# A change to a kernel

A Trainium2 kernel in raw Bass. Each change is traced through the code before it is run; then its result is given, and at the end why.

## The inputs

From the reference program:

~~~python
D_MODEL = 1024
BATCH = 1
SEQ = 1024
DEPTH = 1
MEM_LEN = 256
D_MIX = D_MODEL
GLA_WIDTH = D_MIX // 2
GLA_HEADS = 4
GLA_DV = GLA_WIDTH // GLA_HEADS
GLA_DK = GLA_DV // 2
GLA_KEY_WIDTH = GLA_HEADS * GLA_DK
GATE_RANK = 16
GATE_TAU = 16.0
CHUNK = 64
CONV_WIDTH = D_MIX - GLA_WIDTH
CONV_KERNEL = 31
IN_SIZES = (GLA_KEY_WIDTH, GLA_KEY_WIDTH, GLA_WIDTH, GLA_WIDTH, GATE_RANK, GATE_RANK, 2 * CONV_WIDTH)
IN_WIDTH = sum(IN_SIZES)
XATTN_HEADS = 4
XATTN_DH = D_MODEL // XATTN_HEADS
N_EXPERTS = 32
TOP_K = 4
D_FF_EXPERT = D_MODEL
SWIGLU_ALPHA = 1.702
SWIGLU_LIMIT = 7.0
MOE_BLOCK = 128
RMS_EPS = 1e-6
LN_EPS = 1e-5
kernel_name = "hybrid_gla_conformer_moe_encoder"
_drawn_inputs = setup_inputs
def setup_inputs(seed: int = 0) -> dict:
    key = jax.random.key(seed)
    ks = jax.random.split(key, 32)
    f32 = jnp.float32
    nrm = lambda k, shape, s: jax.random.normal(k, shape, f32) * s
    L = DEPTH
    return {
        "x": nrm(ks[0], (BATCH, SEQ, D_MODEL), 1.0),
        "mem": nrm(ks[1], (BATCH, MEM_LEN, D_MODEL), 1.0),
        "norm_mix_g": 1.0 + nrm(ks[2], (L, D_MODEL), 0.02),
        "w_in": nrm(ks[3], (L, D_MODEL, IN_WIDTH), D_MODEL ** -0.5),
        "gate_w2_fwd": nrm(ks[4], (L, GATE_RANK, GLA_KEY_WIDTH), GATE_RANK ** -0.5),
        "gate_b_fwd": nrm(ks[5], (L, GLA_KEY_WIDTH), 0.1),
        "gate_w2_bwd": nrm(ks[6], (L, GATE_RANK, GLA_KEY_WIDTH), GATE_RANK ** -0.5),
        "gate_b_bwd": nrm(ks[7], (L, GLA_KEY_WIDTH), 0.1),
        "gla_norm_g": 1.0 + nrm(ks[8], (L, GLA_DV), 0.02),
        "conv_w": nrm(ks[9], (L, CONV_KERNEL, CONV_WIDTH), CONV_KERNEL ** -0.5),
        "conv_b": nrm(ks[10], (L, CONV_WIDTH), 0.02),
        "conv_ln_g": 1.0 + nrm(ks[11], (L, CONV_WIDTH), 0.02),
        "conv_ln_b": nrm(ks[12], (L, CONV_WIDTH), 0.02),
        "w_out": nrm(ks[13], (L, D_MIX, D_MODEL), D_MIX ** -0.5),
        "norm_xattn_g": 1.0 + nrm(ks[14], (L, D_MODEL), 0.02),
        "norm_mem_g": 1.0 + nrm(ks[15], (L, D_MODEL), 0.02),
        "xattn_wq": nrm(ks[16], (L, D_MODEL, D_MODEL), D_MODEL ** -0.5),
        "xattn_wk": nrm(ks[17], (L, D_MODEL, D_MODEL), D_MODEL ** -0.5),
        "xattn_wv": nrm(ks[18], (L, D_MODEL, D_MODEL), D_MODEL ** -0.5),
        "xattn_wo": nrm(ks[19], (L, D_MODEL, D_MODEL), D_MODEL ** -0.5),
        "norm_ffn_g": 1.0 + nrm(ks[20], (L, D_MODEL), 0.02),
        "router_w": nrm(ks[21], (L, D_MODEL, N_EXPERTS), D_MODEL ** -0.5),
        "router_b": nrm(ks[22], (L, N_EXPERTS), 0.01),
        "exp_w_up": nrm(ks[23], (L, N_EXPERTS, D_MODEL, 2 * D_FF_EXPERT), D_MODEL ** -0.5),
        "exp_b_up": nrm(ks[24], (L, N_EXPERTS, 2 * D_FF_EXPERT), 0.02),
        "exp_w_down": nrm(ks[25], (L, N_EXPERTS, D_FF_EXPERT, D_MODEL), D_FF_EXPERT ** -0.5),
        "exp_b_down": nrm(ks[26], (L, N_EXPERTS, D_MODEL), 0.02),
        "final_norm_g": 1.0 + nrm(ks[27], (D_MODEL,), 0.02),
    }
def setup_inputs(seed=0):
    import zlib
    import numpy as np
    out = dict(_drawn_inputs(seed))
    spreads = {}
    factors = {'norm_xattn_g': 4.807,
     'norm_mem_g': 3.534,
     'exp_b_up': 5.799,
     'exp_b_down': 17.812,
     'final_norm_g': 9.719,
     'norm_ffn_g': 3.727,
     'router_b': 6.42}
    for name, (base, spread) in spreads.items():
        noise = np.random.default_rng([zlib.crc32(name.encode()), seed]).standard_normal(out[name].shape)
        drawn = base * np.exp(spread * noise) if base else spread * noise
        out[name] = __import__('jax').numpy.asarray(drawn.astype(out[name].dtype))
    for name, factor in factors.items():
        out[name] = (out[name] * factor).astype(out[name].dtype)
    return out
~~~

## The kernel

This version passes the check below. Parts that the changes do not touch are left out, as marked.

~~~python
from contextlib import ExitStack
import concourse.bass as bass
from concourse import mybir
F = mybir.dt.float32
FR = mybir.dt.float32r
BF = mybir.dt.bfloat16
I32 = mybir.dt.int32
U32 = mybir.dt.uint32
U8 = mybir.dt.uint8
ALU = mybir.AluOpType
ACT = mybir.ActivationFunctionType
X = mybir.AxisListType.X
P = 128
S = 1024
D = 1024
KT = D // P
TT = S // P
MT = 2
GH, GDV, GDK = 4, 128, 64
GK = GH * GDK
GW = GH * GDV
CW_ = 512
CT = CW_ // P
TAPS = 31
PAD = TAPS // 2
RANK = 16
TAU = 16.0
XH = 4
XDH = D // XH
# ... lines 30 to 38 left out
TAIL = P // 2
# ... lines 40 to 45 left out
LEVELS = [64, 32, 16, 8, 4, 2, 1]
KIB = 1024
BASE = 16512
def build(nc, A):
    with ExitStack() as ctx:
        def sb(name, shape, dt, kib):
            return nc.alloc_sbuf_tensor_at(name, shape, dt, offset=BASE + int(kib * KIB))
        def sem(name):
            return ctx.enter_context(nc.semaphore(name))
        arena = ctx.enter_context(nc.sbuf_tensor("arena", [P, 212800], U8))
        assert arena is not None
        PS = ctx.enter_context(nc.psum_tensor("PS", [P, 8, 512], F))
        NR = 4
        ring = sb("ring", [P, NR, KT, 256], F, 0)
        xH = sb("xH", [P, KT, S], FR, 32)
        xL = [sb("xL0", [P, 6, S], FR, 149), sb("xL1", [P, 2, S], FR, 181)]
        wiH = [sb(f"wiH{i}", [P, KT, 256], FR, 16 + 8 * i) for i in range(2)]
        wiL = sb("wiL", [P, 2, KT, 256], FR, 0)
        gmb = sb("gmb", [P, D], F, 141)
        o_gla = sb("o_gla", [P, TT, GW], F, 32)
# ... lines 66 to 72 stand in the diff
        kT = sb("kT", [P, 2, S], F, 72)
        v_tm = sb("v_tm", [P, TT, GW], F, 80)
        r_tm = sb("r_tm", [P, TT, GW], F, 96)
        UW = S + 2 * PAD
        u_pad = sb("u_pad", [P, CT, UW], F, 112)
        qxT = sb("qxT", [P, KT, S], F, 149)
        mT = sb("mT", [P, KT, MT * P], F, 173)
        sig = sb("sig", [P, S], F, 129)
        sig_glu = [sig, sb("sig1", [P, S], F, 96)]
        yT = sb("yT", [P, CT, S], F, 133)
# ... lines 83 to 90 stand in the diff
        yL = sb("yL", [P, CT, S], FR, 133)
        wuH = [sb(f"wuH{i}", [P, KT, 256], FR, 120 - 24 * i) for i in range(2)]
# ... lines 93 to 102 left out
        ringL = sb("ringL", [P, NR, KT, 256], FR, 0)
        oxH = sb("oxH", [P, KT, S], FR, 32)
        oxL = sb("oxL", [P, KT, S], FR, 149)
        woH = [sb(f"woH{i}", [P, KT, 256], FR, 96 + 16 * i) for i in range(2)]
        woL = [sb(f"woL{i}", [P, KT, 256], FR, 104 + 16 * i) for i in range(2)]
# ... lines 108 to 114 stand in the diff
        ngb = sb("ngb", [P, GDV], F, 202.25)
# ... lines 116 to 123 stand in the diff
        iot = sb("iot", [P, P], F, 206)
        h3T = sb("h3T", [P, 2, KT, P], F, 96)
# ... lines 126 to 194 left out
        s_const = sem("constants_built")
        s_mask = sem("masks_built")
# ... lines 197 to 203 left out
            norms[n] = {k: sem(f"norm_{n}_{k}") for k in
                        ("stats_by_scalar", "stats_by_vector", "scaled", "turned") + ("drained",) * (n != "z")}
# ... lines 206 to 212 stand in the diff
        s_z, s_zabs, s_zln, s_zmin, s_la, s_scan, s_tot, s_rb, s_dec = (
            sem(n) for n in ("gate_product", "gate_abs", "gate_softplus", "gate_min", "log_decay", "scanned",
                             "totals", "suffix_ready", "window_decay"))
        s_sub, s_ex, s_kq, s_gram, s_sel = (
            sem(n) for n in ("exponent_ready", "decay_ready", "decayed_kq", "gram_product", "scores_selected"))
        s_ket, s_kev, s_U, s_st, s_st0, s_op, s_oe = (
# ... lines 219 to 223 left out
        s_dhi, s_dlp, s_dlv, s_wil = (sem(n) for n in ("dense_hi", "dense_lo_by_pool", "dense_lo_by_vector", "w_in_lo"))
        s_yh, s_yl, s_al = (sem(n) for n in ("y_hi", "y_lo", "a_lo"))
        s_sr, s_osq = sem("r_sigmoid"), sem("o_squares")
# ... lines 227 to 234 left out
        s_gx, s_rk, s_rg, s_oh, s_tm, s_gdt, s_gde, s_bd, s_bdr = (
            sem(n) for n in ("gate_exp", "rank_product", "r_gated", "row_onehot", "token_map_product",
                             "gates_turned", "gates_turned_out", "bias_down_product", "bias_down_added"))
# ... lines 238 to 265 left out
        N_IN, g_out = 11, 19
        SPLIT_BEFORE_TAP = ({7: 5, 15: 6, 23: 7}, {0: 8, 8: 9, 16: 10})
        slot_of = [g % 2 if g < N_IN else g % NR for g in range(len(chunks))]
# ... lines 269 to 272 left out
        def normalised(n):
            h, t = n // TT, n % TT
# ... lines 275 to 280 stand in the diff
            return PS[:, n % 8, 0:width]
# ... lines 282 to 293 left out
        def _(sp):
            sp.dma_start(mem_tm[:], mem_in).then_inc(norms["m"]["loaded"], 16)
            for i in range(4):
                sp.dma_start(xres[:, 2 * i:2 * i + 2, :], x_in[:, 2 * i:2 * i + 2, :]).then_inc(s_xld[i], 16)
            for g, (w, c0) in enumerate(chunks):
                if 2 <= g < N_IN + NR:
                    last = used[min(g, N_IN + 1) - 2]
# ... lines 301 to 306 stand in the diff
                    sp.wait_ge(s_const, 1)
                    fresh_rows = acc_dram[S:S + 2 * P, :].rearrange("(p b) (r c) -> p (b r) c", p=P, c=P)
                    sp.dma_start(fresh_rows, ones[:].unsqueeze(1).broadcast_to(
                        [P, fresh_rows.shape[1], P])).then_inc(s_xre, 16)
                    sp.wait_ge(s_oe, 2 * 16)
                    sp.dma_start(xres[:], x_in).then_inc(s_xre, 16)
# ... lines 313 to 360 left out
            sp.wait_ge(s_out, 16 * TT)
        @block.gpsimd
        def _(pool):
            nc.gpsimd.memset(ones[:], 1.0).then_inc(s_const, 1)
            nc.gpsimd.memset(W2[:], 0.0).then_inc(s_w2z, 1)
            pool.wait_ge(s_const, 1)
            nc.gpsimd.affine_select(out=ident[:], in_=ones[:], compare_op=ALU.is_equal, fill=0.0, base=0,
# ... lines 368 to 382 stand in the diff
                nc.gpsimd.tensor_tensor(ringL[:, slot], ring[:, slot], wuH[c % 2][:].bitcast(F), ALU.subtract
# ... lines 384 to 459 left out
        def _(act):
# ... lines 461 to 470 left out
            def norm_stats(n, src, tiles):
                N = norms[n]
# ... lines 473 to 494 left out
            def drain_memory(groups):
                for n in groups:
                    d = drain("mem", n)
                    dst = kx[:, n, :] if n < 8 else vx[:, n % 2, 256 * ((n - 8) // 2):256 * ((n - 8) // 2 + 1)]
                    nc.scalar.copy(dst, PS[:, 4 + n % 4, 0:256]).then_inc(d, 1)
# ... lines 500 to 566 left out
            for c in range(CT):
                act.wait_ge(s_lnv, 12 + c)
                act.wait_ge(s_lnp, 4)
                nc.scalar.activation(o_gla[:, 2 * c:2 * c + 2, :], yT[:, c, :].rearrange("p (a b) -> p a b", a=2),
                                     ACT.Identity, bias=PV[:, LB + c:LB + c + 1],
                                     scale=PV[:, LG_ + c:LG_ + c + 1]).then_inc(s_lna, 1)
            for c in range(CT):
                act.wait_ge(s_lna, 6 + c)
                nc.scalar.activation(yT[:, c, :], yT[:, c, :], ACT.Sigmoid, bias=PV[:, LB + c:LB + c + 1],
                                     scale=PV[:, LG_ + c:LG_ + c + 1]).then_inc(s_lna, 1)
            def split_w_out(c):
                g = g_out + c
                act.wait_ge(s_ring[slot_of[g]], 16 * fills[g])
                if c == 1:
                    act.wait_ge(s_ov, 6)
                if c >= 2:
                    act.wait_ge(s_mm["out"], TT * (c - 1))
# ... lines 584 to 590 stand in the diff
                    nc.scalar.activation(KQ[:, d, 512 * th:512 * (th + 1)], PS[:, n, :], ACT.Abs,
                                         bias=PV[:, ZB + 2 * d + p:ZB + 2 * d + p + 1]).then_inc(s_zabs, 1)
                act.wait_ge(s_zabs, 4 * (p + 1))
# ... lines 594 to 627 stand in the diff
            for b in range(2):
                for c in range(CT):
                    n = 2 * c + b
                    act.wait_ge(s_at, CT * b + c + 1)
                    nc.scalar.copy(aH[:, c, 512 * b:512 * (b + 1)], PS[:, n, :]).then_inc(s_ae, 1)
# ... lines 633 to 856 left out
        @block.vector
# ... lines 858 to 867 stand in the diff
            nc.vector.tensor_copy(PV[:, 0:NPV], PS[:, 6, 0:NPV]).then_inc(s_pvc, 1)
            nc.vector.tensor_copy(CWT[:], PS[:, 7, 0:TAPS * CT]).then_inc(s_pvc, 1)
            dve.wait_ge(s_pvc, 2)
            def norm_scale(n, src, tiles, g, dst):
                N = norms[n]
# ... lines 873 to 878 left out
                def evac(t):
                    for b in range(2):
                        dve.wait_ge(N["turned"], 2 * t + b + 1)
                        bank = 2 * (t % 4) + b
# ... lines 883 to 895 left out
            def split_norm(n, gain, gains, low_part):
                N = norms[n]
# ... lines 898 to 913 left out
            def x_lo(t):
                cols = slice(P * t, P * (t + 1))
                for b in range(2):
                    dve.wait_ge(s_xh, 2 * t + b + 1)
                    pieces = ((0, 4),) if b == 0 else ((4, 6), (6, 8))
                    for k0, k1 in pieces:
                        dst = xL[0][:, k0:k1, cols] if k0 < 6 else xL[1][:, :, cols]
# ... lines 921 to 930 left out
            def glu_tile(c):
                dve.wait_ge(s_dr["in"], 2 + 8 * (c // 2) + 4 + 2 * (c % 2 + 1))
                uc = u_pad[:, c, PAD:PAD + S]
                nc.vector.tensor_tensor(uc, uc, sig_glu[c % 2][:], ALU.mult).then_inc(s_u, 1)
            for c in range(4):
                w_in_lo(c)
# ... lines 937 to 943 stand in the diff
                for j in range(TAPS):
# ... lines 945 to 978 left out
            for c in range(CT):
                dve.wait_ge(s_lna, 10 + c)
                nc.vector.tensor_tensor(yT[:, c, :].rearrange("p (a b) -> p a b", a=2),
                                        yT[:, c, :].rearrange("p (a b) -> p a b", a=2),
                                        o_gla[:, 2 * c:2 * c + 2, :], ALU.mult).then_inc(s_lnv, 1)
            rg = r_tm[:].rearrange("p w (h c) -> p (w h) c", h=GH)
            def y_lo(i):
                dve.wait_ge(s_yh, 2 - i)
                two = slice(2 * i, 2 * i + 2)
# ... lines 988 to 996 stand in the diff
                    dve.wait_ge(s_zabs, 4 * p + n + 1)
                    nc.vector.tensor_scalar(EX[:, d, 512 * th:512 * (th + 1)], PS[:, n, :],
# ... lines 999 to 1015 stand in the diff
                nc.vector.tensor_copy(TTd[:, 0, 1, :], ends(Rb[:])).then_inc(s_tot, 1)
# ... lines 1017 to 1080 stand in the diff
                    dve.wait_ge(s_U, 14 * p + n + 1)
                    if n >= 2:
                        dve.wait_ge(s_st, 14 * p + n - 1)
# ... lines 1084 to 1104 stand in the diff
            nc.vector.tensor_scalar(st8[:, 1, :], st8[:, 0, :], 1.0 / GDV, RMS_EPS, ALU.mult, ALU.add
                                    ).then_inc(s_ov, 1)
            dve.wait_ge(s_oa, 1)
            nc.vector.reciprocal(st8[:, 3, :], st8[:, 2, :]).then_inc(s_ov, 1)
            dve.wait_ge(s_ov, 2)
            dve.wait_ge(s_rg, 2)
            half = TT * GH // 2
# ... lines 1112 to 1188 left out
            N = norms["z"]
# ... lines 1190 to 1471 left out
        def _(pe):
# ... lines 1473 to 1477 left out
            def norm_turn(n, tiles):
                N = norms[n]
# ... lines 1480 to 1510 left out
            def chunk_rows():
                nonlocal g, n
                pe.wait_ge(s_wil, g + 1)
                for t in range(TT):
                    split_group(n, bank_groups(n, 256), True, slice(0, 256), slice(P * t, P * (t + 1)))
                    n += 1
# ... lines 1517 to 1526 stand in the diff
                    for k in range(KT):
                        w = ring[:, slot_of[g], k, :]
                        if c < 4:
                            lhs, rhs = w[:, P * i:P * (i + 1)], mT[:, k, :]
                        else:
# ... lines 1532 to 1538 stand in the diff
                chunk_T()
            for c in range(4):
                chunk_rows()
            pe.wait_ge(s_dr["in"], 58)
            pe.wait_ge(s_cv, TAPS * CT)
# ... lines 1544 to 1548 left out
            pe.wait_ge(s_lna, CT)
            for th in range(2):
                for c in range(CT):
                    ins = pe.matmul(PS[:, 2 + th, :], ones[:], o_gla[:, 2 * c + th, :],
# ... lines 1553 to 1602 stand in the diff
                        pe.wait_ge(s_st, 14 * p + i - 3)
# ... lines 1604 to 1622 stand in the diff
                for c in range(CT):
                    for i in range(4):
                        ins = pe.transpose(PS[:, 2 * c + b, P * i:P * (i + 1)],
                                           o_gla[:, 4 * b + i, P * c:P * (c + 1)], ident[:])
# ... lines 1627 to 1898 left out
~~~

## The check

Each version is built for the chip and then run in the instruction-level simulator with its race detector on. The run must end, and the outputs must be finite and agree with the reference within bounds. A version can fail by a data race, a semaphore race, a deadlock, NaN or inf, wrong values, a read of memory that it has not written, or a refusal by the build. The simulator fills memory that was never written with NaN and refuses most reads of bytes that still belong to an earlier tile.

## Change 1, to the kernel above

~~~diff
--- before.py
+++ after.py
@@ -66,7 +66,9 @@
         EX = sb("EX", [P, 2, S], F, 48)
         KQ = sb("KQ", [P, 2, S], F, 56)
         KQ2 = sb("KQ2", [P, 2, S], F, 120)
-        KEt = sb("KEt", [P, 4, 512], F, 48)
+        KEt = sb("KEt", [P, 4, 512], F, 173)
+        KQf1 = sb("KQf1", [P, 2, S], F, 0)
+        KE = [KQ2, sb("KE1", [P, 2, S], F, 24)]
         SR = sb("SR", [P, TT, GW], F, 157)
         xres = sb("xres", [P, TT, D], F, 64)
         qT = sb("qT", [P, 2, S], F, 64)
@@ -83,8 +85,9 @@
         mem_tm = sb("mem_tm", [P, MT, D], F, 133)
         Bf = sb("Bf", [P, S], F, 149)
         Rb = sb("Rb", [P, S], F, 153)
-        Ssc = sb("Ssc", [P, 2, TT, P], F, 157)
-        ST = sb("ST", [P, 2, TT, P], F, 165)
+        Ssc = [sb("Ssc0", [P, 2, TT, P], F, 157), sb("Ssc1", [P, 2, TT, P], F, 16)]
+        Dsc = sb("Dsc", [P, 2, TT, 32], F, 193)
+        ST = [sb("ST0", [P, 2, TT, P], F, 165), sb("ST1", [P, 2, TT, P], F, 8)]
         aH = sb("aH", [P, CT, S], FR, 149)
         aL = sb("aL", [P, CT, S], FR, 48)
         yH = [sb(f"yH{i}", [P, 2, S], FR, 165 + 24 * i) for i in range(2)]
@@ -108,7 +111,7 @@
         ident = sb("ident", [P, P], F, 197)
         ones = sb("ones", [P, P], F, 197.5)
         before = sb("before", [P, P], F, 198)
-        masks = sb("masks", [P, 7, P], U8, 198.5)
+        masks = sb("masks", [P, 5, 32], U8, 198.5)
         W2 = sb("W2", [2 * RANK, 2, GK], F, 199.5)
         PV = sb("PV", [P, 64], F, 201.5)
         CWT = sb("CWT", [P, TAPS * CT], F, 201.75)
@@ -116,8 +119,8 @@
         st8 = sb("st8", [P, 4, 32], F, 202.75)
         TTd = sb("TTd", [P, 2, 2, TT], F, 203.25)
         smx = sb("smx", [P, 4, 4], F, 203.4375)
-        xor = sb("xor", [P, P], I32, 203.5)
-        mtmp = sb("mtmp", [P, P], F, 204)
+        xor = sb("xor", [P, 32], I32, 203.5)
+        mtmp = sb("mtmp", [P, 32], F, 204)
         PVr = sb("PVr", [64, P], F, 204.5)
         CWr = sb("CWr", [TAPS * CT, P], F, 205)
         pid = sb("pid", [P, 8], F, 205.5)
@@ -206,7 +209,7 @@
         norms["m"]["loaded"] = sem("memory_loaded")
         s_mm = {k: sem(f"{k}_product") for k in ("mem", "in", "out", "q", "o")}
         s_dr = {k: sem(f"{k}_drained") for k in ("mem", "in", "out", "q", "o")}
-        s_pad = sem("margins_zeroed")
+        s_plc = sem("scores_placed")
         s_u = sem("glu_ready")
         s_cv = sem("conv_tap")
         s_lnp, s_lna, s_lnv = sem("ln_by_tensor"), sem("ln_by_scalar"), sem("ln_by_vector")
@@ -275,6 +278,25 @@
             return 4 * TT * h + min(4 * t + 6, 4 * TT)
         def score_bank(n):
             return PS[:, n % 3, 0:256]
+        DIAG = (0, 3, 4, 5, 6, 7)
+        def exps_of(p, step):
+            base = {"ends": (14, 18), "starts": (16, 20)}
+            return base[step][p] if step in base else (0, 22)[p] + 2 * step
+        def differences_of(p, step):
+            return (14, 16)[p] if step == "ends" else (0, 18)[p] + 2 * step
+        def products_of(p, step):
+            base = {"ends": (8, 10), "starts": (9, 11)}
+            return base[step][p] if step in base else (0, 11)[p] + step + 1
+        def decayed_q(p):
+            return (kT[:, 0, :], qT[:, 0, :]) if p == 0 else (KQf1[:, 0, :], KQf1[:, 1, :])
+        def value_banks(p, w):
+            return 4 + 2 * (w % 2) if p == 0 else 2 * (w % 4)
+        STEPS_AFTER = {3: (0, 4), 4: (4, 8), 5: (8, 12), 6: (12, 14)}
+        def gram_banks(L):
+            return 2 * (L % 2)
+        def diag_scores(L, rows=slice(0, P)):
+            b = gram_banks(L)
+            return PS[rows, b:b + 2, 0:256].rearrange("p h (w c) -> p h w c", w=TT)
         GM, ZB, CB, LG_, LB = 0, 8, 12, 16, 20
         NPV = 24
         def bank_groups(n, width=512):
@@ -301,6 +323,10 @@
                     sp.wait_ge(s_mm[last[0]], last[1])
                 elif g >= NR:
                     sp.wait_ge(s_mm[used[g - NR][0]], used[g - NR][1])
+                if g == g_out:
+                    sp.wait_ge(s_ket, 8)
+                if g == g_out + 1:
+                    sp.wait_ge(s_op, 32)
                 sp.dma_start(ring[:, slot_of[g]], w[:, c0:c0 + 256].rearrange("(k p) n -> p k n", p=P)
                              ).then_inc(s_ring[slot_of[g]], 16)
                 if g == 18 + NR:
@@ -368,15 +394,15 @@
                                     pattern=[[-1, P]], channel_multiplier=1).then_inc(s_const, 1)
             nc.gpsimd.affine_select(out=before[:], in_=ones[:], compare_op=ALU.is_gt, fill=0.0, base=0,
                                     pattern=[[1, P]], channel_multiplier=-1).then_inc(s_const, 1)
-            nc.gpsimd.iota(xor[:], pattern=[[1, P]], base=0, channel_multiplier=0).then_inc(s_const, 1)
-            nc.gpsimd.iota(mtmp[:].bitcast(I32), pattern=[[0, P]], base=0, channel_multiplier=1).then_inc(s_const, 1)
+            nc.gpsimd.iota(xor[:], pattern=[[1, 32]], base=0, channel_multiplier=0).then_inc(s_const, 1)
+            nc.gpsimd.iota(mtmp[:].bitcast(I32), pattern=[[0, 32]], base=0, channel_multiplier=1).then_inc(s_const, 1)
             nc.gpsimd.iota(pid[:], pattern=[[P, 8]], base=1, channel_multiplier=1,
                            allow_small_or_imprecise_dtypes=True).then_inc(s_const, 1)
             nc.gpsimd.iota(iot[:], pattern=[[1, P]], base=0, channel_multiplier=0,
                            allow_small_or_imprecise_dtypes=True).then_inc(s_const, 1)
             for c in range(CT):
-                nc.gpsimd.memset(u_pad[:, c, 0:PAD], 0.0).then_inc(s_pad, 1)
-                nc.gpsimd.memset(u_pad[:, c, PAD + S:UW], 0.0).then_inc(s_pad, 1)
+                nc.gpsimd.memset(u_pad[:, c, 0:PAD], 0.0).then_inc(s_const, 1)
+                nc.gpsimd.memset(u_pad[:, c, PAD + S:UW], 0.0).then_inc(s_const, 1)
             def w_out_lo(c):
                 pool.wait_ge(s_dhi, N_IN + c + 1)
                 slot = slot_of[g_out + c]
@@ -584,7 +610,9 @@
                 nc.scalar.copy(wuH[c % 2][:], ring[:, slot_of[g]]).then_inc(s_dhi, 1)
             def split_y(i):
                 nc.scalar.copy(yH[i][:], yT[:, 2 * i:2 * i + 2, :]).then_inc(s_yh, 1)
-            for p in range(2):
+            def softplus(p):
+                if p:
+                    act.wait_ge(s_gram, 16)
                 for n in range(4):
                     d, th = n // 2, n % 2
                     act.wait_ge(s_z, 4 * p + n + 1)
@@ -594,34 +622,94 @@
                 nc.scalar.activation(KQ[:], KQ[:], ACT.Exp, scale=-1.0).then_inc(s_zln, 1)
                 act.wait_ge(s_zln, 2 * p + 1)
                 nc.scalar.activation(KQ[:], KQ[:], ACT.Ln, bias=1.0).then_inc(s_zln, 1)
-                drain_memory(range(8 * p, 8 * p + 4))
-                if p == 0:
-                    nc.scalar.activation(SR[:], r_tm[:], ACT.Sigmoid).then_inc(s_sr, 1)
+            def window_decays(p):
                 act.wait_ge(s_tot, 2 * (p + 1))
                 nc.scalar.activation(TTd[:, 1], TTd[:, 0], ACT.Exp, scale=1.0 / TAU).then_inc(s_dec, 1)
-                for l in range(8):
-                    act.wait_ge(s_sub, 8 * p + l + 1)
-                    nc.scalar.activation(EX[:], EX[:], ACT.Exp, scale=1.0 / TAU).then_inc(s_ex, 1)
-                    if l == 0:
-                        drain_memory(range(8 * p + 4, 8 * p + 8))
-                    if l == 7:
-                        for b in range(4):
-                            act.wait_ge(s_ket, 4 * p + b + 1)
-                            nc.scalar.copy(KEt[:, b, :], PS[:, b, :]).then_inc(s_kev, 1)
-                act.wait_ge(s_U, 14 * (p + 1))
-                nc.scalar.activation(EX[:, 0, :], Bf[:], ACT.Exp, scale=1.0 / TAU)
+            def exps(p, step):
+                for i in range(2):
+                    act.wait_ge(s_sub, differences_of(p, step) + i + 1)
+                    nc.scalar.activation(EX[:, i, :], EX[:, i, :], ACT.Exp, scale=1.0 / TAU).then_inc(s_ex, 1)
+            def exps_from_starts(p):
+                act.wait_ge(s_kq, products_of(p, "ends"))
+                nc.scalar.activation(EX[:, 0, :], Bf[:], ACT.Exp, scale=1.0 / TAU).then_inc(s_ex, 1)
                 nc.scalar.activation(EX[:, 1, :], Rb[:], ACT.Exp, scale=1.0 / TAU).then_inc(s_ex, 1)
+            def place_halves(p):
+                act.wait_ge(s_gram, 2 * (8 * p + 2))
+                for hh in range(2):
+                    for h in range(2):
+                        rows, cols = slice(64 * h, 64 * (h + 1)), slice(64 * (1 - h), 64 * (2 - h))
+                        ins = nc.scalar.copy(Ssc[p][rows, hh, :, cols], PS[rows, gram_banks(1) + hh, :].rearrange(
+                            "p (w c) -> p w c", w=TT))
+                ins.then_inc(s_plc, 1)
+            def place_quarters(p):
+                act.wait_ge(s_gram, 2 * (8 * p + 3))
+                for q in range(4):
+                    rows, other = slice(32 * q, 32 * (q + 1)), q ^ 1
+                    ins = nc.scalar.copy(Ssc[p][rows, :, :, 32 * other:32 * (other + 1)], diag_scores(2, rows))
+                ins.then_inc(s_plc, 1)
+            def place_diagonal(p):
+                act.wait_ge(s_sel, 6 * (p + 1))
+                for q in range(4):
+                    rows = slice(32 * q, 32 * (q + 1))
+                    ins = nc.scalar.copy(Ssc[p][rows, :, :, rows], Dsc[rows, :, :, :])
+                ins.then_inc(s_plc, 1)
+            def keys_turned(p):
                 if p:
-                    act.wait_ge(s_lnv, 19)
-                    split_y(1)
-                    split_w_out(0)
-                for n in range(16):
-                    act.wait_ge(s_op, 16 * p + n + 1)
-                    w, hh = n // 2, n % 2
-                    h = 2 * p + hh
-                    nc.scalar.activation(sig[:, P * (n % 8):P * (n % 8 + 1)], PS[:, n % 4, 0:P], ACT.Square,
-                                         accum_out=st8[:, 0, GH * w + h:GH * w + h + 1]).then_inc(s_osq, 1)
-                    nc.scalar.copy(o_gla[:, w, GDV * h:GDV * (h + 1)], PS[:, n % 4, 0:P]).then_inc(s_oe, 1)
+                    act.wait_ge(s_U, 14)
+                for b in range(4):
+                    act.wait_ge(s_ket, 4 * p + b + 1)
+                    nc.scalar.copy(KEt[:, b, :], PS[:, 4 + b, :]).then_inc(s_kev, 1)
+            def drain_values(p, windows):
+                for w in windows:
+                    for hh in range(2):
+                        h, bank = 2 * p + hh, value_banks(p, w) + hh
+                        act.wait_ge(s_op, 16 * p + 2 * w + hh + 1)
+                        sq = (2 * w + hh) % 8
+                        nc.scalar.activation(sig[:, P * sq:P * (sq + 1)], PS[:, bank, 0:P], ACT.Square,
+                                             accum_out=st8[:, 0, GH * w + h:GH * w + h + 1]).then_inc(s_osq, 1)
+                        nc.scalar.copy(o_gla[:, w, GDV * h:GDV * (h + 1)], PS[:, bank, 0:P]).then_inc(s_oe, 1)
+            softplus(0)
+            drain_memory(range(4))
+            nc.scalar.activation(SR[:], r_tm[:], ACT.Sigmoid).then_inc(s_sr, 1)
+            drain_memory(range(4, 8))
+            window_decays(0)
+            for l in range(7):
+                exps(0, l)
+                if l == 2:
+                    place_halves(0)
+                if l == 3:
+                    place_quarters(0)
+                if l >= 3:
+                    drain_memory((5 + l,))
+            exps(0, "ends")
+            drain_memory((12,))
+            place_diagonal(0)
+            drain_memory((13,))
+            exps_from_starts(0)
+            drain_memory((14, 15))
+            keys_turned(0)
+            softplus(1)
+            window_decays(1)
+            exps(1, "ends")
+            exps_from_starts(1)
+            drain_values(0, range(4))
+            exps(1, 0)
+            exps(1, 1)
+            drain_values(0, (4, 5))
+            exps(1, 2)
+            place_halves(1)
+            drain_values(0, (6, 7))
+            exps(1, 3)
+            place_quarters(1)
+            keys_turned(1)
+            for l in range(4, 7):
+                exps(1, l)
+            place_diagonal(1)
+            act.wait_ge(s_lnv, 19)
+            act.wait_ge(s_plc, 6)
+            split_y(1)
+            split_w_out(0)
+            drain_values(1, range(TT))
             act.wait_ge(s_ov, 1)
             nc.scalar.activation(st8[:, 2, :], st8[:, 1, :], ACT.Sqrt).then_inc(s_oa, 1)
             split_y(0)
@@ -858,10 +946,12 @@
         def _(dve):
             dve.wait_ge(s_const, 5)
             nc.vector.tensor_tensor(xor[:], xor[:], mtmp[:].bitcast(I32), ALU.bitwise_xor).then_inc(s_mask, 1)
-            for l, s in enumerate(LEVELS):
-                dve.wait_ge(s_mask, 2 * l + 1)
+            dve.wait_ge(s_mask, 1)
+            nc.vector.tensor_scalar(xor[:], xor[:], 31, None, ALU.bitwise_and).then_inc(s_mask, 1)
+            for l, s in enumerate(LEVELS[2:]):
+                dve.wait_ge(s_mask, 2 * l + 2)
                 nc.vector.tensor_scalar(mtmp[:], xor[:], float(2 * s), None, ALU.is_lt).then_inc(s_mask, 1)
-                dve.wait_ge(s_mask, 2 * l + 2)
+                dve.wait_ge(s_mask, 2 * l + 3)
                 nc.vector.scalar_tensor_tensor(out=masks[:, l, :], in0=xor[:], scalar=float(s), in1=mtmp[:],
                                                op0=ALU.is_ge, op1=ALU.mult).then_inc(s_mask, 1)
             dve.wait_ge(s_pvt, 2)
@@ -937,7 +1027,7 @@
             glu_tile(0)
             glu_tile(1)
             w_in_lo(4)
-            dve.wait_ge(s_pad, 2 * CT)
+            dve.wait_ge(s_const, 7 + 2 * CT)
             cv = 0
             for c2 in range(2):
                 dve.wait_ge(s_u, 2 * c2 + 2)
@@ -988,9 +1078,10 @@
                 nc.vector.tensor_tensor(yL[:, two, :], yT[:, two, :], yH[i][:].bitcast(F), ALU.subtract
                                         ).then_inc(s_yl, 1)
             dve.wait_ge(s_par, 10 * 16)
-            for p in range(2):
-                if p:
-                    dve.wait_ge(s_kq, 9 * p)
+            wins = lambda ap: ap.rearrange("p (w c) -> p w c", w=TT)
+            ends = lambda ap: wins(ap)[:, :, P - 1:P].rearrange("p w c -> p (w c)")
+            tot = lambda d: TTd[:, 0, d, :].unsqueeze(2).broadcast_to([P, TT, P])
+            def gate_minima(p):
                 for n in range(4):
                     d, th = n // 2, n % 2
                     dve.wait_ge(s_z, 4 * p + n + 1)
@@ -999,17 +1090,16 @@
                                             PV[:, ZB + 2 * d + p:ZB + 2 * d + p + 1], 0.0,
                                             ALU.add, ALU.min).then_inc(s_zmin, 1)
                 dve.wait_ge(s_zmin, 4 * (p + 1))
+            def cumulated(p):
                 dve.wait_ge(s_zln, 2 * (p + 1))
                 nc.vector.tensor_tensor(EX[:], EX[:], KQ[:], ALU.subtract).then_inc(s_la, 1)
                 dve.wait_ge(s_la, p + 1)
-                for d, dst in ((0, Bf), (1, Rb)):
+                for d, to in ((0, Bf), (1, Rb)):
                     for w in range(TT):
-                        nc.vector.tensor_tensor_scan(out=dst[:, P * w:P * (w + 1)], data0=ones[:],
+                        nc.vector.tensor_tensor_scan(out=to[:, P * w:P * (w + 1)], data0=ones[:],
                                                      data1=EX[:, d, P * w:P * (w + 1)], initial=0.0,
                                                      op0=ALU.mult, op1=ALU.add).then_inc(s_scan, 1)
                 dve.wait_ge(s_scan, 16 * (p + 1))
-                wins = lambda ap: ap.rearrange("p (w c) -> p w c", w=TT)
-                ends = lambda ap: wins(ap)[:, :, P - 1:P].rearrange("p w c -> p (w c)")
                 if p:
                     dve.wait_ge(s_st, 14 * p)
                 nc.vector.tensor_copy(TTd[:, 0, 0, :], ends(Bf[:])).then_inc(s_tot, 1)
@@ -1017,64 +1107,50 @@
                 dve.wait_ge(s_tot, 2 * (p + 1))
                 nc.vector.tensor_tensor(Rb[:], EX[:, 1, :], Rb[:], ALU.subtract).then_inc(s_rb, 1)
                 dve.wait_ge(s_rb, 2 * p + 1)
-                tot = lambda d: TTd[:, 0, d, :].unsqueeze(2).broadcast_to([P, TT, P])
                 nc.vector.tensor_tensor(wins(Rb[:]), wins(Rb[:]), tot(1), ALU.add).then_inc(s_rb, 1)
                 dve.wait_ge(s_rb, 2 * p + 2)
-                def exponents(l):
-                    s = LEVELS[l]
-                    v3 = lambda ap: ap.rearrange("p (g h c) -> p g h c", h=2, c=s)
-                    bref = v3(Bf[:])[:, :, 0, s - 1:s].broadcast_to([P, S // (2 * s), s])
-                    rref = v3(Rb[:])[:, :, 1, 0:1].broadcast_to([P, S // (2 * s), s])
-                    B_, R_, K_, Q_ = v3(Bf[:]), v3(Rb[:]), v3(EX[:, 0, :]), v3(EX[:, 1, :])
-                    nc.vector.tensor_tensor(K_[:, :, 0, :], bref, B_[:, :, 0, :], ALU.subtract)
-                    nc.vector.tensor_tensor(K_[:, :, 1, :], rref, R_[:, :, 1, :], ALU.subtract)
-                    nc.vector.tensor_tensor(Q_[:, :, 0, :], R_[:, :, 0, :], rref, ALU.subtract)
-                    nc.vector.tensor_tensor(Q_[:, :, 1, :], B_[:, :, 1, :], bref, ALU.subtract).then_inc(s_sub, 1)
-                def select(l):
-                    for b in range(4):
-                        hh, half = b // 2, b % 2
-                        L = 8 * p + l
-                        dve.wait_ge(s_gram, 4 * L + b + 1)
-                        if l and b == 0:
-                            dve.wait_ge(s_sel, 4 * L)
-                        scores = Ssc[:, hh, 4 * half:4 * half + 4, :]
-                        products = PS[:, 4 * (L % 2) + b, :].rearrange("p (w c) -> p w c", w=4)
-                        if l == 0:
-                            ins = nc.vector.tensor_copy(scores, products)
-                        else:
-                            ins = nc.vector.copy_predicated(
-                                scores, masks[:, l - 1:l, :].broadcast_to([P, 4, P]), products)
-                        ins.then_inc(s_sel, 1)
-                exponents(0)
-                if p == 0:
-                    dve.wait_ge(s_sr, 1)
-                    dve.wait_ge(s_dr["in"], 58)
-                    nc.vector.tensor_tensor(r_tm[:], r_tm[:], SR[:], ALU.mult).then_inc(s_rg, 1)
-                dve.wait_ge(s_rg, 1)
-                for l in range(7):
-                    dve.wait_ge(s_ex, 9 * p + l + 1)
-                    if l >= 2:
-                        dve.wait_ge(s_gram, 32 * p + 4 * l)
-                    dst = (KQ, KQ2)[l % 2]
-                    nc.vector.tensor_tensor(dst[:, 0, :], EX[:, 0, :], kT[:, p, :], ALU.mult)
-                    nc.vector.tensor_tensor(dst[:, 1, :], EX[:, 1, :], qT[:, p, :], ALU.mult).then_inc(s_kq, 1)
-                    dve.wait_ge(s_kq, 9 * p + l + 1)
-                    if l < 6:
-                        exponents(l + 1)
-                    else:
-                        nc.vector.tensor_tensor(wins(EX[:, 0, :]), tot(0), wins(Bf[:]), ALU.subtract)
-                        nc.vector.tensor_tensor(wins(EX[:, 1, :]), tot(1), wins(Rb[:]),
-                                                ALU.subtract).then_inc(s_sub, 1)
-                    select(l)
-                dve.wait_ge(s_ex, 9 * p + 8)
-                nc.vector.tensor_tensor(KQ2[:, 0, :], EX[:, 0, :], kT[:, p, :], ALU.mult)
-                nc.vector.tensor_tensor(KQ2[:, 1, :], EX[:, 1, :], kT[:, p, :], ALU.mult).then_inc(s_kq, 1)
-                select(7)
-                nc.vector.memset(ST[:, 0, 0, :], 0.0).then_inc(s_st0, 1)
-                nc.vector.memset(ST[:, 1, TT - 1, :], 0.0).then_inc(s_st0, 1)
+            def exponents(l):
+                s = LEVELS[l]
+                v3 = lambda ap: ap.rearrange("p (g h c) -> p g h c", h=2, c=s)
+                bref = v3(Bf[:])[:, :, 0, s - 1:s].broadcast_to([P, S // (2 * s), s])
+                rref = v3(Rb[:])[:, :, 1, 0:1].broadcast_to([P, S // (2 * s), s])
+                B_, R_, K_, Q_ = v3(Bf[:]), v3(Rb[:]), v3(EX[:, 0, :]), v3(EX[:, 1, :])
+                nc.vector.tensor_tensor(K_[:, :, 0, :], bref, B_[:, :, 0, :], ALU.subtract)
+                nc.vector.tensor_tensor(K_[:, :, 1, :], rref, R_[:, :, 1, :], ALU.subtract).then_inc(s_sub, 1)
+                nc.vector.tensor_tensor(Q_[:, :, 0, :], R_[:, :, 0, :], rref, ALU.subtract)
+                nc.vector.tensor_tensor(Q_[:, :, 1, :], B_[:, :, 1, :], bref, ALU.subtract).then_inc(s_sub, 1)
+            def exponents_to_ends():
+                nc.vector.tensor_tensor(wins(EX[:, 0, :]), tot(0), wins(Bf[:]), ALU.subtract).then_inc(s_sub, 1)
+                nc.vector.tensor_tensor(wins(EX[:, 1, :]), tot(1), wins(Rb[:]), ALU.subtract).then_inc(s_sub, 1)
+            def select(p, l):
+                L = 8 * p + l
+                dve.wait_ge(s_gram, 2 * (L + 1))
+                if l == 0:
+                    if p:
+                        dve.wait_ge(s_plc, 3 * p)
+                    ins = nc.vector.tensor_copy(Dsc[:], diag_scores(L))
+                else:
+                    dve.wait_ge(s_sel, 6 * p + DIAG.index(l))
+                    mask = masks[:, l - 3:l - 2, :].unsqueeze(1).broadcast_to([P, 2, TT, 32])
+                    ins = nc.vector.copy_predicated(Dsc[:], mask, diag_scores(L))
+                ins.then_inc(s_sel, 1)
+            def decayed(p, step, to, k, q):
+                dve.wait_ge(s_ex, exps_of(p, step) + 1)
+                nc.vector.tensor_tensor(to[0], EX[:, 0, :], k, ALU.mult)
+                dve.wait_ge(s_ex, exps_of(p, step) + 2)
+                nc.vector.tensor_tensor(to[1], EX[:, 1, :], q, ALU.mult).then_inc(s_kq, 1)
+                dve.wait_ge(s_kq, products_of(p, step))
+            def keys_to_ends(p):
+                decayed(p, "ends", (KE[p][:, 0, :], KE[p][:, 1, :]), kT[:, p, :], kT[:, p, :])
+            def queries_from_starts(p):
+                decayed(p, "starts", decayed_q(p), qT[:, p, :], qT[:, p, :])
+            def empty_states(p):
+                nc.vector.memset(ST[p][:, 0, 0, :], 0.0).then_inc(s_st0, 1)
+                nc.vector.memset(ST[p][:, 1, TT - 1, :], 0.0).then_inc(s_st0, 1)
                 dve.wait_ge(s_st0, 2 * (p + 1))
                 dve.wait_ge(s_dec, p + 1)
-                for n in range(14):
+            def states(p, first, last):
+                for n in range(first, last):
                     d = n % 2
                     w = n // 2 if d == 0 else TT - 1 - n // 2
                     to = w + 1 if d == 0 else w - 1
@@ -1084,21 +1160,60 @@
                     for hh in range(2):
                         a, b = GDK * hh, GDK * (hh + 1)
                         ins = nc.vector.scalar_tensor_tensor(
-                            out=ST[a:b, d, to, :], in0=ST[a:b, d, w, :], scalar=TTd[a:b, 1, d, w:w + 1],
+                            out=ST[p][a:b, d, to, :], in0=ST[p][a:b, d, w, :], scalar=TTd[a:b, 1, d, w:w + 1],
                             in1=PS[a:b, 4 + n % 4, P * hh:P * (hh + 1)], op0=ALU.mult, op1=ALU.add)
                     ins.then_inc(s_st, 1)
-                dve.wait_ge(s_ex, 9 * p + 9)
-                nc.vector.tensor_tensor(KQ[:, 0, :], EX[:, 0, :], qT[:, p, :], ALU.mult)
-                nc.vector.tensor_tensor(KQ[:, 1, :], EX[:, 1, :], qT[:, p, :], ALU.mult).then_inc(s_kq, 1)
-                if p == 0:
-                    nc.vector.tensor_tensor(rg, rg, ngb[:].unsqueeze(1).broadcast_to([P, TT * GH, GDV]), ALU.mult
-                                            ).then_inc(s_rg, 1)
+            gate_minima(0)
+            cumulated(0)
+            exponents(0)
+            dve.wait_ge(s_sr, 1)
+            dve.wait_ge(s_dr["in"], 58)
+            nc.vector.tensor_tensor(r_tm[:], r_tm[:], SR[:], ALU.mult).then_inc(s_rg, 1)
+            dve.wait_ge(s_rg, 1)
+            for l in range(7):
+                if l >= 2:
+                    dve.wait_ge(s_gram, 2 * l)
+                to = (KQ, KQ2)[l % 2]
+                decayed(0, l, (to[:, 0, :], to[:, 1, :]), kT[:, 0, :], qT[:, 0, :])
+                if l < 6:
+                    exponents(l + 1)
                 else:
-                    y_lo(1)
-                    dve.wait_ge(s_dhi, N_IN + 1)
-                    slot = slot_of[g_out]
-                    nc.vector.tensor_tensor(ringL[:, slot], ring[:, slot], wuH[0][:].bitcast(F), ALU.subtract
-                                            ).then_inc(s_wil, 1)
+                    exponents_to_ends()
+                if l in DIAG:
+                    select(0, l)
+            keys_to_ends(0)
+            select(0, 7)
+            queries_from_starts(0)
+            gate_minima(1)
+            empty_states(0)
+            states(0, 0, 14)
+            nc.vector.tensor_tensor(rg, rg, ngb[:].unsqueeze(1).broadcast_to([P, TT * GH, GDV]), ALU.mult
+                                    ).then_inc(s_rg, 1)
+            cumulated(1)
+            exponents_to_ends()
+            keys_to_ends(1)
+            queries_from_starts(1)
+            exponents(0)
+            empty_states(1)
+            for l in range(7):
+                if l >= 2:
+                    dve.wait_ge(s_gram, 2 * (8 + l))
+                if l == 1:
+                    dve.wait_ge(s_ket, 4)
+                to = (KQ, KQ2)[l % 2]
+                decayed(1, l, (to[:, 0, :], to[:, 1, :]), kT[:, 1, :], qT[:, 1, :])
+                if l < 6:
+                    exponents(l + 1)
+                if l in DIAG:
+                    select(1, l)
+                if l in STEPS_AFTER:
+                    states(1, *STEPS_AFTER[l])
+            select(1, 7)
+            y_lo(1)
+            dve.wait_ge(s_dhi, N_IN + 1)
+            slot = slot_of[g_out]
+            nc.vector.tensor_tensor(ringL[:, slot], ring[:, slot], wuH[0][:].bitcast(F), ALU.subtract
+                                    ).then_inc(s_wil, 1)
             og = o_gla[:].rearrange("p w (h c) -> p (w h) c", h=GH)
             dve.wait_ge(s_oe, 32)
             dve.wait_ge(s_osq, 32)
@@ -1517,10 +1632,10 @@
                 g += 1
             norm_turn("m", MT)
             norm_turn("x", TT)
-            def memory_chunk(c):
+            def memory_chunk(c, halves=(0, 1)):
                 nonlocal g
                 pe.wait_ge(s_ring[slot_of[g]], 16 * fills[g])
-                for i in range(2):
+                for i in halves:
                     m = 2 * c + i
                     if m >= 4:
                         pe.wait_ge(s_dr["mem"], m - 3)
@@ -1532,7 +1647,8 @@
                             lhs, rhs = mT[:, k, P * i:P * (i + 1)], w
                         ins = pe.matmul(PS[:, 4 + m % 4, 0:256], lhs, rhs, start=(k == 0), stop=(k == KT - 1))
                     ins.then_inc(s_mm["mem"], 1)
-                g += 1
+                if halves[-1] == 1:
+                    g += 1
             n = 0
             chunk_T(fts=1)
             for c in range(6):
@@ -1553,50 +1669,52 @@
                                     start=(c == 0), stop=(c == CT - 1))
                 ins.then_inc(s_lnp, 1)
             pe.wait_ge(s_lnv, 10)
-            for p in range(2):
-                if p:
-                    pe.wait_ge(s_oe, 16 * p)
+            def gates(p):
                 for i in range(4):
                     d, th = i // 2, i % 2
                     pe.matmul(PS[:, i, :], W2[:, d, P * p:P * (p + 1)], gT[:, 512 * th:512 * (th + 1)],
                               start=True, stop=True).then_inc(s_z, 1)
-                if p:
-                    pe.wait_ge(s_st, 14 * p)
-                memory_chunk(4 * p)
-                memory_chunk(4 * p + 1)
-                for l in range(8):
-                    L = 8 * p + l
-                    if l == 0:
-                        pe.wait_ge(s_zmin, 4 * (p + 1))
-                        pe.wait_ge(s_zabs, 4 * (p + 1))
-                    else:
-                        pe.wait_ge(s_kq, 9 * p + l)
-                        if l >= 2:
-                            pe.wait_ge(s_sel, 4 * (L - 1))
-                    K_, Q_ = (kT[:, p, :], qT[:, p, :]) if l == 0 else (
-                        (KQ, KQ2)[(l - 1) % 2][:, i, :] for i in range(2))
-                    for b in range(4):
-                        hh, half = b // 2, b % 2
-                        for w in range(4):
-                            a = slice(P * (4 * half + w), P * (4 * half + w + 1))
+            def scores(p, l):
+                L = 8 * p + l
+                if l == 0:
+                    pe.wait_ge(s_zmin, 4 * (p + 1))
+                    pe.wait_ge(s_zabs, 4 * (p + 1))
+                else:
+                    pe.wait_ge(s_kq, products_of(p, l - 1))
+                    if l in (3, 4):
+                        pe.wait_ge(s_plc, 3 * p + l - 2)
+                    elif l >= 2:
+                        pe.wait_ge(s_sel, 6 * p + DIAG.index(l - 2) + 1)
+                K_, Q_ = (kT[:, p, :], qT[:, p, :]) if l == 0 else (
+                    (KQ, KQ2)[(l - 1) % 2][:, i, :] for i in range(2))
+                size = 64 if l == 1 else 32
+                for w in range(TT):
+                    for q in range(P // size):
+                        partner = q ^ 1 if l in (1, 2) else q
+                        for hh in range(2):
                             hp = slice(GDK * hh, GDK * (hh + 1))
-                            ins = pe.matmul(PS[:, 4 * (L % 2) + b, P * w:P * (w + 1)], K_[hp, a], Q_[hp, a],
-                                            start=True, stop=True)
-                        ins.then_inc(s_gram, 1)
-                    if l == 0:
-                        memory_chunk(4 * p + 2)
-                        memory_chunk(4 * p + 3)
-                        pe.wait_ge(s_dr["mem"], 8 * (p + 1))
-                pe.wait_ge(s_kq, 9 * p + 8)
-                pe.wait_ge(s_sel, 32 * (p + 1))
+                            keys = slice(P * w + size * q, P * w + size * (q + 1))
+                            queries = slice(P * w + size * partner, P * w + size * (partner + 1))
+                            ins = pe.matmul(PS[size * q:size * (q + 1), gram_banks(L) + hh, size * w:size * (w + 1)],
+                                            K_[hp, keys], Q_[hp, queries], start=True, stop=True)
+                            if w == TT - 1 and q == P // size - 1:
+                                ins.then_inc(s_gram, 1)
+            def turn_keys(p):
+                pe.wait_ge(s_kq, products_of(p, "ends"))
+                if p == 0:
+                    pe.wait_ge(s_dr["mem"], 16)
+                else:
+                    pe.wait_ge(s_oe, 16)
                 for b in range(4):
                     for i in range(4):
                         m = 4 * b + i
-                        ins = pe.transpose(PS[:, b, P * i:P * (i + 1)],
-                                           KQ2[:, m // TT, P * (m % TT):P * (m % TT + 1)], ident[:])
+                        ins = pe.transpose(PS[:, 4 + b, P * i:P * (i + 1)],
+                                           KE[p][:, m // TT, P * (m % TT):P * (m % TT + 1)], ident[:])
                     ins.then_inc(s_ket, 1)
-                pe.wait_ge(s_kev, 4 * (p + 1))
-                for i in range(14):
+            def updates(p, first, last):
+                if first == 0:
+                    pe.wait_ge(s_kev, 4 * (p + 1))
+                for i in range(first, last):
                     d = i % 2
                     w = i // 2 if d == 0 else TT - 1 - i // 2
                     if i >= 4:
@@ -1604,19 +1722,58 @@
                     m = TT * d + w
                     pe.matmul(PS[:, 4 + i % 4, 0:256], KEt[:, m // 4, P * (m % 4):P * (m % 4 + 1)],
                               v_tm[:, w, 256 * p:256 * (p + 1)], start=True, stop=True).then_inc(s_U, 1)
-                pe.wait_ge(s_kq, 9 * p + 9)
-                pe.wait_ge(s_st, 14 * (p + 1))
-                for i in range(16):
-                    w, hh = i // 2, i % 2
-                    h = 2 * p + hh
-                    if i >= 4:
-                        pe.wait_ge(s_oe, 16 * p + i - 3)
-                    o = PS[:, i % 4, 0:P]
-                    hp = slice(GDK * hh, GDK * (hh + 1))
+            def values(p, windows):
+                for w in windows:
+                    if w == 0:
+                        pe.wait_ge(s_kq, products_of(p, "starts"))
+                        pe.wait_ge(s_st, 14 * (p + 1))
+                        pe.wait_ge(s_plc, 3 * (p + 1))
+                    ahead = 2 if p == 0 else 4
+                    if w >= ahead:
+                        pe.wait_ge(s_oe, 16 * p + 2 * (w - ahead) + 2)
                     tw = slice(P * w, P * (w + 1))
-                    pe.matmul(o, Ssc[:, hh, w, :], v_tm[:, w, P * h:P * (h + 1)], start=True, stop=False)
-                    pe.matmul(o, KQ[hp, 0, tw], ST[hp, 0, w, :], start=False, stop=False)
-                    pe.matmul(o, KQ[hp, 1, tw], ST[hp, 1, w, :], start=False, stop=True).then_inc(s_op, 1)
+                    o = [PS[:, value_banks(p, w) + hh, 0:P] for hh in range(2)]
+                    for hh in range(2):
+                        h = 2 * p + hh
+                        pe.matmul(o[hh], Ssc[p][:, hh, w, :], v_tm[:, w, P * h:P * (h + 1)], start=True, stop=False)
+                    for d in range(2):
+                        for hh in range(2):
+                            hp = slice(GDK * hh, GDK * (hh + 1))
+                            ins = pe.matmul(o[hh], decayed_q(p)[d][hp, tw], ST[p][hp, d, w, :], start=False,
+                                            stop=d == 1)
+                            if d == 1:
+                                ins.then_inc(s_op, 1)
+            gates(0)
+            memory_chunk(0)
+            memory_chunk(1)
+            scores(0, 0)
+            memory_chunk(2)
+            memory_chunk(3)
+            for l in range(1, 8):
+                scores(0, l)
+                memory_chunk(4 + (l - 1) // 2, ((l - 1) % 2,))
+            memory_chunk(7, (1,))
+            turn_keys(0)
+            pe.wait_ge(s_sel, 6)
+            gates(1)
+            updates(0, 0, 14)
+            scores(1, 0)
+            values(0, range(4))
+            scores(1, 1)
+            values(0, (4, 5))
+            scores(1, 2)
+            values(0, (6, 7))
+            turn_keys(1)
+            scores(1, 3)
+            updates(1, 0, 4)
+            scores(1, 4)
+            updates(1, 4, 8)
+            scores(1, 5)
+            updates(1, 8, 12)
+            scores(1, 6)
+            updates(1, 12, 14)
+            scores(1, 7)
+            values(1, range(TT))
             pe.wait_ge(s_oe, 32)
             for b in range(2):
                 pe.wait_ge(s_ov, 4 + 2 * b)
~~~

### Trace

1. Hunks in order.
 - Buffers: KEt moves to 173. KQf1 is at 0, KE1 at 24, Ssc1 at 16, ST1 at 8 and Dsc at 193. `masks`, `xor` and `mtmp` shrink to 32 columns.
 - Semaphores: `s_pad` becomes `s_plc`, and the pad memsets count on `s_const`.
 - Helpers give the semaphore counts and banks.
 - SP: waits before `g_out` and `g_out + 1`.
 - Pool: 32-wide iotas.
 - ACT: the p loop becomes a list of calls, with `place_*` copies to Ssc.
 - DVE: masks over `LEVELS[2:]`, `select` into Dsc, two increments of `s_sub` per level.
 - PE: small score tiles in banks 0-3, key transposes in 4-7, values in 4-7 (p=0) or 0-7 (p=1).

2. KEt, 4·512·4 = 8 KiB, takes 173-181, exactly `mT`. Can a memory matmul still read mT? `keys_turned(0)` waits `s_ket`, and `turn_keys(0)` comes after `memory_chunk(7, (1,))` and waits `s_dr["mem"]` 16. All reads are finished. For p=1 `act.wait_ge(s_U, 14)` covers the old KEt readers.

3. Ring aliases: slot 0 is KQf1, slot 1 ST1, slot 2 Ssc1, slot 3 KE1. Memory chunks are g=11..18, so chunks 4..7 use slots 3,0,1,2. The first alias writer is `keys_to_ends(1)`, behind `s_st` 14, hence behind updates(0), turn_keys(0) and all drains. ACT's Ssc1 write waits `s_gram` 20, later still. On the reload side, g=19 (slot 3) waits `s_ket` 8, the last read of KE1. g=20 (slot 0) waits `s_op` 32, and g=21,22 follow on the same SP sequencer. Could the wait deadlock? `split_w_out(0)` needs only g=19, and `s_ket` 8 does not depend on it. `values(1)` needs no later ring fill. Closed.

4. Dsc, 2·8·32·4 = 2 KiB, is 193-195, inside yH1 (189-197). `split_y(1)` follows `act.wait_ge(s_plc, 6)`, after the last Dsc read. Any occupant declared in lines 93-102 or 67-72 that are left out cannot be checked.

5. Masks. `s_mask`: xor gives 1, AND gives 2, l=0 waits 2 then 3, l=4 waits 10 then 11. The counts match. The value is column ^ p, and `& 31` leaves column ^ (p mod 32); indices 0..4 are s=16,8,4,2,1, and `l - 3` for l=3..7 selects them. The Trainium skill states that bitwise mode takes raw bits, immediates included; 31 is an integer literal. `s_const`: seven Pool increments, then 8 memsets, all on Pool; the wait is 7+8=15.

6. Score tiles: K=64 rows at 0 or 64, output 32 or 64 partitions at `size * q`, including 96. Is 96 legal? The Trainium skill's TensorE page lists 0/32/64/96 as column positions. Two row tiles of one tiling mode in one bank and quadrant would collide, but hh=0 writes bank b and hh=1 bank b+1; column tiles may share a bank. Columns: l=1 uses 64·8=512, the others 32·8=256. Each matmul is its own start/stop group. Increments fire at w=7, last q, for both hh: 2 per level.

7. Coverage of Ssc: halves write the 64-column opposite blocks, quarters 32(q^1), the diagonal 32q. That is all 128 columns of every row. Level s=64 feeds l=1, s=32 feeds l=2, the rest lie inside 32-blocks. Nothing is left unwritten.

8. Bank reuse. l=2 waits `s_sel` 6p+1; l=3 and 4 wait `s_plc` 3p+1 and 3p+2; l=5,6,7 wait `s_sel` 6p+2, +3, +4. Each is the reader of l-2. gates(1) in banks 0-3 waits `s_sel` 6, and the two place reads were passed at l=3,4. scores(1,0) waits zmin 8 and zabs 8. values(0) waits `s_st` 14 before banks 4-7, then w=2 waits `s_oe` 2. turn_keys(1) waits `s_oe` 16; updates(1) waits `s_kev` 8; values(1) waits `s_st` 28 and `s_plc` 6, which implies `s_sel` 12.

9. Counters. `s_kq`: p=0 levels 1..7, ends 8, starts 9; p=1 ends 10, starts 11, levels 12..18. `s_ex`: p=0 reaches 18; p=1 ends 19-20, starts 21-22, level l from 23+2l. `s_sub`: p=0 levels 1..14, ends 15-16; p=1 ends 17-18, level l from 19+2l. DVE and ACT call in exactly this order.

10. Deadlock, p=0. m=8 after scores(0,1) waits `s_dr` 5, drained before the loop. m=12 after scores(0,5) waits 9: drain(8) comes at ACT l=3, needing gram 6. m=13, 14, 15 wait 10, 11, 12, from l=4,5,6. `place_diagonal(0)` waits `s_sel` 6, and select(0,7) needs scores(0,7), whose PE predecessor m=13 has its drain at l=4. No cycle.

11. Deadlock, p=1. exps(1,0) sits behind drain_values(0, 0..3), which needs values after scores(1,0); those need `s_kq` 9, `s_st` 14, `s_plc` 3, all met. scores(1,1) needs kq 12. drain (4,5) follows scores(1,1); scores(1,2) needs kq 13, sel 7. place_halves(1) needs gram 20. drain (6,7) feeds `s_oe` 16 for turn_keys(1). place_quarters needs gram 22, and scores(1,3) waits plc 4. updates(1,0,4) need `s_kev` 8 from keys_turned(1), which precedes exps(1,4). states(1,0,4) follow select(1,3), then scores(1,4) and l=4. The last, updates 12-13, wait `s_st` 23 and 24, given by states 8..9. It advances.

12. Overwrites in place. `decayed_q(0)` writes kT[:,0] and qT[:,0]. kT's readers were scores(0,0) (gram 2 waited), and the level products and keys_to_ends(0) (kq 8 waited). The first product reads qT, and the second reads the same view of it and overwrites it in place. KE[0] is KQ2, last read by scores(0,6), gram 14 waited in select(0,6); KQ2's reuse at p=1 l=1 waits `s_ket` 4. KQ rewritten by softplus(1) waits `s_gram` 16. wuH0 (120) overlaps KQ2; `s_sel` 12 implies scores(1,6) finished.

13. EX, Bf and Rb. ACT overwrites EX for the starts only after `s_kq` 8 or 10. The scans of cumulated(1) overwrite Bf and Rb after DVE passed `s_ex` 18. TTd is rewritten after `s_st` 14, and `s_dec` 1 was waited. SR (157-173) is overwritten by Ssc0 and ST0 after `s_rg` 1, through `s_sub` of level 1.

14. Operand forms. copy_predicated has [P,2,8,32] operands, three free dims, one PSUM input and a U8 mask in SBUF. ACT copies start at 0/32/64/96 with at most three free dims.

15. No fault is found. The riskiest access is the reuse of the ring slots, closed by `sp.wait_ge(s_ket, 8)` and `sp.wait_ge(s_op, 32)`. The remaining doubt is the left-out declarations near 193 KiB. The forecast is a pass.

Verdict before the run: it passes the check (chance of passing: 83 in 100).

### Result

The version passed the check. It also gave the right result on a Trainium2 chip.

## Why change 1 passed

A near version deadlocked:

~~~text
DeadlockException: Deadlock detected!
simulate(): machine quiescent with 30 timeline(s) still parked — deadlock:
  core 0 I-1183: parked on SemWait { wait: SyncWait { sync_type: semaphore, id: 159, ant_name: Some("exponent_ready"), wait_mode: sem_ge_imm, wait_value: Some(23), wait_reg: None }, receive_overhead_ns: 8 }
  core 0 I-245: parked on SemWait { wait: SyncWait { sync_type: semaphore, id: 169, ant_name: Some("gla_product"), wait_mode: sem_ge_imm, wait_value: Some(32), wait_reg: None }, receive_overhead_ns: 0 }
[cut]
~~~

From that version to this one:

~~~diff
--- before.py
+++ after.py
@@ -69,4 +69,5 @@
         KEt = sb("KEt", [P, 4, 512], F, 173)
         KQf1 = sb("KQf1", [P, 2, S], F, 0)
+        KE = [KQ2, sb("KE1", [P, 2, S], F, 24)]
         SR = sb("SR", [P, TT, GW], F, 157)
         xres = sb("xres", [P, TT, D], F, 64)
@@ -323,4 +324,6 @@
                 elif g >= NR:
                     sp.wait_ge(s_mm[used[g - NR][0]], used[g - NR][1])
+                if g == g_out:
+                    sp.wait_ge(s_ket, 8)
                 if g == g_out + 1:
                     sp.wait_ge(s_op, 32)
@@ -1139,7 +1142,5 @@
                 dve.wait_ge(s_kq, products_of(p, step))
             def keys_to_ends(p):
-                if p:
-                    dve.wait_ge(s_ket, 4)
-                decayed(p, "ends", (KQ2[:, 0, :], KQ2[:, 1, :]), kT[:, p, :], kT[:, p, :])
+                decayed(p, "ends", (KE[p][:, 0, :], KE[p][:, 1, :]), kT[:, p, :], kT[:, p, :])
             def queries_from_starts(p):
                 decayed(p, "starts", decayed_q(p), qT[:, p, :], qT[:, p, :])
@@ -1199,5 +1200,5 @@
                     dve.wait_ge(s_gram, 2 * (8 + l))
                 if l == 1:
-                    dve.wait_ge(s_ket, 8)
+                    dve.wait_ge(s_ket, 4)
                 to = (KQ, KQ2)[l % 2]
                 decayed(1, l, (to[:, 0, :], to[:, 1, :]), kT[:, 1, :], qT[:, 1, :])
@@ -1709,5 +1710,5 @@
                         m = 4 * b + i
                         ins = pe.transpose(PS[:, 4 + b, P * i:P * (i + 1)],
-                                           KQ2[:, m // TT, P * (m % TT):P * (m % TT + 1)], ident[:])
+                                           KE[p][:, m // TT, P * (m % TT):P * (m % TT + 1)], ident[:])
                     ins.then_inc(s_ket, 1)
             def updates(p, first, last):
~~~

The easiest place to break is KQ2 at p=1, l=1. DVE must hold off `decayed(1, 1, ...)` until the transposes reading KQ2 have finished. On PE, `turn_keys(1)` comes after `scores(1, 2)`, which waits `s_kq` for `products_of(1, 1)` = 11+1+1 = 13, the increment of that same `decayed(1, 1, ...)`.

The near version turned the p=1 keys from KQ2, so l=1 waited `s_ket` 8. That needs `turn_keys(1)`, which needs `s_kq` 13, which DVE had not issued: a cycle.

The message fits. `exponent_ready` 23 is ACT's first wait of `exps(1, 2)` (18+4+1), fed by `exponents(2)`, which DVE issues after `decayed(1, 1, ...)`. `gla_product` 32 is likely SP's `s_op` wait, a consequence. The two printed entries do not show the DVE and PE waits; the cycle comes from the code.

Here `KE1` holds the p=1 keys, so l=1 needs only `dve.wait_ge(s_ket, 4)`, given by `turn_keys(0)` before any p=1 score. `KE1` lies at 24, ring slot 3 (19 % 4), and `if g == g_out: sp.wait_ge(s_ket, 8)` keeps the reload off it. The rule, from the code: a wait must not need an instruction queued behind one that needs an increment which the waiter issues only after that wait.

The trace in hindsight. One detail is false: step 4 calls lines 67-72 left out, but they stand in the diff, and none of their buffers reaches 193 KiB. The deciding ones are 3, which finds `KE1` in slot 3 and closes its reload with `s_ket` 8, and 12, which sets KQ2's reuse against `s_ket` 4. Step 11 records "scores(1,2) needs kq 13" but does not set it beside that wait; step 3's order, `turn_keys(0)` before `s_st` 14, closes it. Step 4 and the doubt in step 15 rested on left-out declarations near 193 KiB; the pass settles that for the simulator, and the chip run gave the right result.

To carry over. When the products of two passes share a buffer and the second pass is reordered, follow each reuse wait to its incrementing instruction, and check that nothing queued ahead of that instruction on its engine needs the waiter's next increment. If the operand moves to a free ring slot, check that the slot's next load waits for its last reader.
